# A change to a kernel

A Trainium2 kernel in raw Bass. Each change is traced through the code before it is run; then its result is given, and at the end why.

## The inputs

From the reference program:

~~~python
D_MODEL = 1024
BATCH = 1
SEQ = 256
DEPTH = 2
N_MIXERS = 2
N_A = (DEPTH + 1) // 2
N_B = DEPTH // 2
EPS = 1e-6
A_HEADS = 4
A_DQK = D_MODEL // 8
A_DV = D_MODEL // 4
A_CHUNK = 64
A_TOK = 2 * A_HEADS * A_DQK + 2 * A_HEADS * A_DV + 2 * A_HEADS
B_HEADS = 16
B_KV_HEADS = 2
B_GROUP = B_HEADS // B_KV_HEADS
B_HD = D_MODEL // 16
B_WINDOW = 128
B_BLOCK = 128
B_TOK = (B_HEADS + 2 * B_KV_HEADS) * B_HD
ROT_DIM = B_HD // 4
ROPE_THETA = 500000.0
N_MEM = 256
M_HEADS = 4
M_HD = D_MODEL // 8
M_Q = M_HEADS * M_HD
A_IN = A_TOK + M_Q
B_IN = B_TOK + M_Q
A_OUT = A_HEADS * A_DV + M_Q
B_OUT = B_HEADS * B_HD + M_Q
D_FF = 256 * ((8 * D_MODEL // 3 + 255) // 256)
DEPTH_2 = 1
CHUNK = 64
SSD_EXPAND = 2
SSD_INNER = SSD_EXPAND * D_MODEL
SSD_HEAD_DIM = 64
SSD_HEADS = SSD_INNER // SSD_HEAD_DIM
SSD_GROUPS = 4
SSD_HPG = SSD_HEADS // SSD_GROUPS
SSD_STATE = 128
SSD_CONV = 4
SSD_XBC = SSD_INNER + 2 * SSD_GROUPS * SSD_STATE
SCONV_DIM = D_MODEL
SCONV_K = 3
def setup_inputs(seed=0):
    out = dict(first_inputs(seed))
    for name, value in second_inputs(seed + 1).items():
        if name != "x":
            out[name + "_2"] = value
    return out
def setup_inputs(seed=0):
    import zlib
    import numpy as np
    out = dict(_drawn_inputs(seed))
    spreads = {}
    factors = {'mem_norm_g': 8.0,
     'ffn2_norm_g': 2.892,
     'xa_q_norm_g': 8.0,
     'xa_k_norm_g': 8.0,
     'a_h_norm_g': 3.782,
     'b_q_norm_g': 8.0,
     'b_k_norm_g': 8.0,
     'b_sinks': 200.0,
     'ssd_conv_b_2': 30.692,
     'norm_mix_w_2': 3.495,
     'd_skip_2': 57.0,
     'ssd_norm_w_2': 41.845,
     'norm_ffn_w_2': 5.353}
    for name, (base, spread) in spreads.items():
        noise = np.random.default_rng([zlib.crc32(name.encode()), seed]).standard_normal(out[name].shape)
        drawn = base * np.exp(spread * noise) if base else spread * noise
        out[name] = __import__('jax').numpy.asarray(drawn.astype(out[name].dtype))
    for name, factor in factors.items():
        out[name] = (out[name] * factor).astype(out[name].dtype)
    return out
~~~

## The kernel

This version passes the check below. Parts that the changes do not touch are left out, as marked.

~~~python
from contextlib import ExitStack
import concourse.bass as bass
import numpy as np
from concourse import mybir
F32 = mybir.dt.float32
F32R = mybir.dt.float32r
I32 = mybir.dt.int32
ALU = mybir.AluOpType
ACT = mybir.ActivationFunctionType
AXX = mybir.AxisListType.X
P = 128
T = 256
# ... lines 13 to 63 left out
def build(nc, a, out, known=None):
# ... lines 65 to 69 left out
    with ExitStack() as ctx:
# ... lines 71 to 351 left out
        def _(pool):
# ... lines 353 to 375 left out
            def mixa():
                for h in range(4):
                    pool.wait_ge(act_done, act_.at(f"A e {h}"))
                    for j, o in enumerate((0, 2 * P)):
                        blk = a_e[:, h, o:o + P]
                        pool.affine_select(out=blk, in_=blk, compare_op=ALU.is_ge, fill=0.0, base=0, pattern=[[1, P]],
                                           channel_multiplier=-1).then_inc(pool_done, pool_(f"A e {h} {j}"))
                for j in range(4):
                    pool.wait_ge(act_done, act_.at(f"A tanh {j}"))
                    og = a_o[:, 2 * j:2 * j + 2]
                    pool.tensor_scalar(og, og, 0.5, 0.5, ALU.mult, ALU.add).then_inc(pool_done, pool_(f"A gate {j}"))
            def mixb():
                for j, (t0, n) in enumerate(B_STEPS):
                    xt = b_x[:, t0:t0 + n]
                    pool.wait_ge(pe_done, pe_.at(f"B rot {j}"))
                    pool.tensor_tensor(xt, xt, wide(rope[:, 0, :], n), ALU.mult).then_inc(pool_done, pool_(f"B cos {j}"))
                    pool.wait_ge(vec_done, vec.at(f"B sin {j}"))
                    pool.wait_ge(pool_done, pool_.at(f"B cos {j}"))
                    pool.tensor_tensor(xt, xt, tiles(b_rot[:, j % 2])[:, 0:n], ALU.add).then_inc(pool_done, pool_(f"B x {j}"))
            def norm(n):
                pool.wait_ge(squared, 4 * n + 2)
                for c in range(1, 4):
                    if c > 1:
                        pool.wait_ge(squared, 4 * n + c + 1)
                        pool.wait_ge(sq_summed, 3 * n + c - 1)
                    pool.tensor_tensor(sq[:, 0], sq[:, 0], sq[:, c], ALU.add).then_inc(sq_summed, 1)
            def weigh(j):
                for h in range(4 * j, 4 * j + 4):
                    pool.wait_ge(act_done, act_.at(f"S e {h}"))
                    pool.wait_ge(vec_done, vec.at(f"S CB {h // 8}"))
                    pool.tensor_tensor(s_e[:, h % 6], s_e[:, h % 6], s_cb[:, h // 8], ALU.mult).then_inc(pool_done, pool_(f"S s {h}"))
            def gate(c):
                q, t0 = 2 * (c % 2), conv_tile(c)
                pool.wait_ge(act_done, act_.at(f"S th {c}"))
                pool.tensor_scalar(s_in[:, q:q + 2], s_in[:, q:q + 2], 1.0, None, ALU.add).then_inc(pool_done, pool_(f"S th {c}"))
# ... lines 411 to 421 stand in the diff
                        pool.wait_ge(pe_done, pe_.at(f"S zsum {i - 2}"))
                    z = s_z[:, 2 * (i % 2):2 * (i % 2) + 2]
                    pool.tensor_tensor(s_zsq[:, i % 2], z[:, 0], z[:, 1], ALU.add).then_inc(pool_done, pool_(f"S zsq {i}"))
            for name, _, _ in PHASES[:-1]:
                norm(norm_of[name][0])
                if name in ("mixa", "mixb", "ssd"):
                    {"mixa": mixa, "mixb": mixb, "ssd": ssd}[name]()
        @block.scalar
        def _(act):
            roots = [0]
            def round_(u, i=0):
                if isinstance(i, int) and u + 6 * i >= NU:
                    return
                act.wait_ge(w_landed[u % RING], 16 * (u // RING + 1) + 32 * i)
                if u >= RING:
                    act.wait_ge(w_used, u - RING + 1 + 6 * i)
                act.activation(w_hi[:, u % RING, :], w_raw[:, u % RING, :], ACT.Copy).then_inc(w_rounded, 1)
            def evacuated(u, i=0):
                act.wait_ge(drained[u % RING], fills[u] + 2 * i)
            def norm(n, gain, split=True):
                src = x if n else mem_t
                def squares():
                    for c in range(4):
                        act.activation(sq[:, c], src[:, 2 * c:2 * c + 2], ACT.Square).then_inc(squared, 1)
                if n == 1:
                    act.wait_ge(stat_done, 1)
                    act.wait_ge(x_new, 8)
                    squares()
                    act.wait_ge(w_used, U["ffn0"])
                for c in range(4):
                    act.wait_ge(x_new, 4 * n + c + 1)
                    if split:
                        for k in (2 * c, 2 * c + 1):
                            act.activation(xg_hi[:, k], src[:, k], ACT.Identity, scale=col(gain, k)).then_inc(xh_ready, 1)
                if n == 0:
                    round_(1)
                if n != 1:
                    squares()
# ... lines 460 to 613 left out
            def mixb(n, gain):
# ... lines 615 to 647 left out
                def exps(b):
                    act.wait_ge(vec_done, vec.at(f"B sink {b}"))
                    for h in range(4 * b, 4 * b + 4):
                        for blk, (lo, hi) in enumerate(BLOCKS):
                            s = b_s[:, h % 8, lo:hi]
                            act.activation(s, s, ACT.Exp, scale=b_r[:, blk, h:h + 1], bias=b_stat[:, 1, h, blk:blk + 1],
                                           accum_out=b_stat[:, 2, h, blk:blk + 1]).then_inc(act_done, act_(f"B exp {h} {blk}"))
                    st = b_stat[:, 3, 4 * b:4 * b + 4]
                    act.activation(st, st, ACT.Exp).then_inc(act_done, act_(f"B sink {b}"))
# ... lines 657 to 663 left out
                exps(0)
                turned(0)
                exps(1)
# ... lines 667 to 671 left out
                exps(2)
# ... lines 673 to 675 left out
                exps(3)
# ... lines 677 to 680 left out
            def ssd(n, gain):
# ... lines 682 to 685 left out
                root(rs_y[:, :], rs_v[:, :])
                round_(u + 4)
                act.activation(a_log, a_log, ACT.Exp).then_inc(act_done, act_("S a"))
                act.wait_ge(vec_done, vec.at("S -abs"))
                act.activation(s_dtl, s_dtl, ACT.Exp).then_inc(act_done, act_("S dt exp"))
                act.wait_ge(act_done, act_.at("S dt exp"))
                act.activation(s_dtl, s_dtl, ACT.Ln, bias=ones[0:32, 0:1]).then_inc(act_done, act_("S softplus"))
                act.preload_act_table_set(SETS["exp"])
                def tap(c):
                    q = 2 * (c % 2)
                    evacuated(U["bc"] + c)
                    for t in range(2):
                        if c > 1:
                            act.wait_ge(pool_done, pool_.at(f"S x {c - 2}"))
                        act.activation(s_cv[:, q + t], s_in[:, q + t], ACT.Identity, scale=col("conv_w3", conv_tile(c) + t),
                                       bias=col("conv_b", conv_tile(c) + t)).then_inc(act_done, act_(f"S tap {c} {t}"))
                def tanh(c):
                    q = 2 * (c % 2)
                    act.wait_ge(vec_done, vec.at(f"S tap0 {c} 1"))
                    act.activation(s_in[:, q:q + 2], s_cv[:, q:q + 2], ACT.Tanh, scale=0.5).then_inc(act_done, act_(f"S th {c}"))
                def exps(j):
                    for h in range(4 * j, 4 * j + 4):
                        if h % 2 == 0:
                            act.wait_ge(vec_done, vec.at(f"S seg {h + 1} 2"))
                            for i in (h, h + 1):
                                act.activation(s_e[:, i % 6, P:2 * P], half(i % 4 // 2, i)[:, P:], ACT.Exp,
                                               bias=bias_col[:, 64 + i:65 + i]).then_inc(act_done, act_(f"S e {i} 1"))
                        e = blocks02(h)
                        act.activation(e, e, ACT.Exp).then_inc(act_done, act_(f"S e {h}"))
                for c in range(28):
                    if c > 1:
                        round_(U["bc"] + c + 2)
# ... lines 718 to 725 stand in the diff
                        evacuated(U["z"] + i)
                        act.activation(s_zth[:, q], s_z[:, q], ACT.Tanh, scale=0.5).then_inc(act_done, act_(f"S zth {i}"))
                        z_square(i)
                    if 21 <= c < 25:
                        branch_gate(s_gate[:, c - 21], "ga", c - 21)
                    if c in (19, 23):
                        root(g_y, g_v)
                        act.preload_act_table_set(SETS["exp"])
                    if c == 21:
                        high(range(0, 8))
                    if c == 24:
                        high(range(8, 12))
                    if c >= 25:
                        branch_gate(s_gate_b[c - 25], "gb", c - 25)
                    if c == 25:
                        high(range(12, 16))
                for j in range(8):
                    round_(U["aproj"] + j + 2)
                    if j == 0:
                        branch_gate(s_gate_b[3], "gb", 3)
                u = U["sconv"]
                def conv_high(j):
                    act.wait_ge(vec_done, vec.at(f"S sy {j}"))
                    act.activation(y_hi[:, 2 * j:2 * j + 2], tiles(sc_b[:, j % 2]), ACT.Copy).then_inc(act_done, act_(f"S shi {j}"))
                for j in range(4):
                    k, q = u + 3 * j, j % 2
                    round_(k + 2)
                    if j:
                        conv_high(j - 1)
                    round_(k + 3)
                    round_(k + 4)
                    evacuated(k + 1)
# ... lines 758 to 792 left out
        def _(dve):
            roots = [0]
            def split(u, i=0):
                if isinstance(i, int) and u + 6 * i >= NU:
                    return
                s = u % RING
                dve.wait_ge(w_rounded, u + 1 + 6 * i)
                dve.tensor_tensor(w_lo[:, s, :], w_raw[:, s, :], w_hi[:, s, :].bitcast(F32),
                                  ALU.subtract).then_inc(w_split, 1)
# ... lines 802 to 1000 left out
            def mixa(n, gain, factor):
# ... lines 1002 to 1050 left out
                dve.scalar_tensor_tensor(out=g[:, GL], in0=ps[0:4, STAT, 0:T], scalar=-1.0, in1=g[:, GE], op0=ALU.mult,
                                         op1=ALU.max).then_inc(vec_done, vec("A -den"))
                dve.wait_ge(vec_done, vec.at("A -den"))
                dve.tensor_tensor(g[:, GL], ps[0:4, STAT, 0:T], g[:, GL], ALU.max).then_inc(vec_done, vec("A den"))
                dve.wait_ge(vec_done, vec.at("A den"))
                dve.reciprocal(g[:, GL], g[:, GL]).then_inc(vec_done, vec("A rden"))
                evac(a_vt[:, 6:8], u + 8)
                split(u + 11)
                evac(xq_a[:, 0:2], u + 9)
                split(u + 12)
                evac(xq_a[:, 2:4], u + 10)
                split(u + 13)
                for h in range(4):
                    dve.wait_ge(pe_done, pe_.at(f"A num {h}"))
                    dve.wait_ge(act_done, act_.at("A rden 1"))
                    dve.tensor_tensor(a_h[:, 2 * h:2 * h + 2], tiles(ps[:, h, :]), wide(a_rden[:, h]),
                                      ALU.mult).then_inc(vec_done, vec(f"A h {h}"))
                evac(a_o[:, 0:2], u + 11)
                split(u + 14)
                query_root("A")
                dve.wait_ge(pe_done, pe_.at("A hsum"))
                root(KB(28, 4), ps[:, 0:2, :].rearrange("p a b -> p (a b)"), KB(24, 4), KB(28, 4), KB(32, 4), 1.0 / T, name="A heads")
                evac(a_o[:, 2:4], u + 12)
                split(u + 15)
                mem_max("A")
                for k in range(8):
                    dve.scalar_tensor_tensor(out=a_h[:, k], in0=a_h[:, k], scalar=col("h_norm", k), in1=tiles(KB(28, 4))[:, k // 2],
                                             op0=ALU.mult, op1=ALU.mult).then_inc(vec_done, vec(f"A hn {k}"))
                def gated(j):
                    dve.wait_ge(pool_done, pool_.at(f"A gate {j}"))
                    dve.wait_ge(vec_done, vec.at(f"A hn {2 * j + 1}"))
                    dve.tensor_tensor(a_h[:, 2 * j:2 * j + 2], a_h[:, 2 * j:2 * j + 2], a_o[:, 2 * j:2 * j + 2],
# ... lines 1083 to 1092 stand in the diff
                split(v + 2)
                mem_probs("A", p_a)
                gated(3)
                low_a(3)
                split(v + 3)
                mem_low("A", 4)
                for j in range(4, 8):
                    split(v + j)
            def mixb(n, gain, factor):
                u, v = U["mixb"], U["mixb_out"]
                norm(n, gain, factor, u - 1)
                split(u + 2)
                split(u + 3)
                token_root(n)
                def sine(j):
                    t0, w = B_STEPS[j]
                    dve.wait_ge(pe_done, pe_.at(f"B rot {j}"))
                    if j > 1:
                        dve.wait_ge(pool_done, pool_.at(f"B x {j - 2}"))
                    dve.tensor_tensor(tiles(b_rot[:, j % 2])[:, 0:w], tiles(rot_bank(j)[:, 0:w * T]), wide(rope[:, 1, :], w),
                                      ALU.mult).then_inc(vec_done, vec(f"B sin {j}"))
                def window_scores(b):
                    for h in range(4 * b, 4 * b + 4):
                        dve.wait_ge(pe_done, pe_.at(f"B s {h}"))
                        if h >= 8:
                            dve.wait_ge(pe_done, pe_.at(f"B pT {h - 8}"))
                        dve.tensor_tensor(b_s[:, h % 8], ps[:, BANK["S", h], 0:384], window[:, :], ALU.add).then_inc(vec_done, vec(f"B s {h}"))
                def maxima(b):
                    for h in range(4 * b, 4 * b + 4):
                        for blk, (lo, hi) in enumerate(BLOCKS):
                            dve.wait_ge(vec_done, vec.at(f"B s {h}"))
                            dve.tensor_reduce(b_stat[:, 0, h, blk:blk + 1], b_s[:, h % 8, lo:hi], AXX, ALU.max).then_inc(vec_done, vec(f"B max {h} {blk}"))
# ... lines 1125 to 1134 left out
                def probs(b):
                    _, _, den, sk, inv = (b_stat[:, k, 4 * b:4 * b + 4] for k in range(5))
                    dve.wait_ge(act_done, act_.at(f"B sink {b}"))
                    dve.tensor_tensor(den, den, sk, ALU.add).then_inc(vec_done, vec(f"B den {b}"))
                    dve.wait_ge(vec_done, vec.at(f"B den {b}"))
                    dve.reciprocal(inv, den).then_inc(vec_done, vec(f"B inv {b}"))
                    dve.wait_ge(vec_done, vec.at(f"B inv {b}"))
                    for h in range(4 * b, 4 * b + 4):
                        for blk, (lo, hi) in enumerate(BLOCKS):
                            s = b_s[:, h % 8, lo:hi]
                            dve.tensor_scalar(s, s, b_stat[:, 4, h, blk:blk + 1], None, ALU.mult).then_inc(vec_done, vec(f"B p {h} {blk}"))
                def low(b):
                    dve.wait_ge(act_done, act_.at(f"B hi {b}"))
                    dve.tensor_tensor(y_lo[:, 2 * b:2 * b + 2], tiles(ps[:, STAT, :]), y_hi[:, 2 * b:2 * b + 2].bitcast(F32),
                                      ALU.subtract).then_inc(vec_done, vec(f"B lo {b}"))
                evac(xq_b[:, 0:2], u)
                evac(xq_b[:, 2:4], u + 1)
                split(u + 4)
                evac(b_x[:, 8:10], u + 2)
                split(u + 5)
                query_root("B")
                evac(b_x[:, 0:2], u + 3)
                mem_max("B")
                dve.wait_ge(pe_done, pe_.at("B sum"))
                root(b_ry, ps[:, STAT, T:], b_rv, b_ry, b_rt, 1.0 / B_HD)
                dve.scalar_tensor_tensor(out=b_x[:, 8], in0=b_x[:, 8], scalar=col("b_k"), in1=b_ry, op0=ALU.mult,
                                         op1=ALU.mult).then_inc(vec_done, vec("B n 0"))
                split(u + 6)
                mem_probs("B", p_b)
                evac(b_x[:, 2:4], u + 4)
                sine(0)
                split(v)
                evac(b_x[:, 4:6], u + 5)
                sine(1)
                split(v + 1)
                mem_low("B", 0)
                evac(b_x[:, 6:8], u + 6)
                sine(2)
# ... lines 1173 to 1185 stand in the diff
                probs(1)
                split(v + 3)
                low(0)
                split(v + 4)
                low(1)
# ... lines 1191 to 1198 stand in the diff
                split(v + 6)
                low(3)
                split(v + 7)
            def ssd(n, gain, factor):
                u = U["dt"]
                norm(n, gain, factor, u - 1)
                split(u + 2)
                split(u + 3)
                token_root(n)
                dve.wait_ge(w_used, u + 1)
                dve.tensor_tensor(s_dtx, ps[0:32, bank(u), 0:T], rstd[0:32, :], ALU.mult).then_inc(drained[u % RING], 1)
                dve.wait_ge(drained[u % RING], fills[u])
                dve.tensor_scalar(s_dtx, s_dtx, dt_bias, None, ALU.add).then_inc(vec_done, vec("S dt x"))
                dve.wait_ge(vec_done, vec.at("S dt x"))
                dve.scalar_tensor_tensor(out=s_dtl, in0=s_dtx, scalar=-1.0, in1=s_dtx, op0=ALU.mult, op1=ALU.min).then_inc(vec_done, vec("S -abs"))
                for e in range(2):
                    dve.tensor_scalar(d_half[64 * e:64 * e + 64], d_all[64 * e:64 * e + 64].rearrange("p (j e) -> p e j", e=2)[:, e], 0.5, None,
                                      ALU.mult).then_inc(vec_done, vec(f"S d {e}"))
                def dt_rows():
                    dve.wait_ge(act_done, act_.at("S softplus"))
                    dve.scalar_tensor_tensor(out=s_dt, in0=s_dtx, scalar=0.0, in1=s_dtl, op0=ALU.max, op1=ALU.add).then_inc(vec_done, vec("S dt"))
                    dve.wait_ge(vec_done, vec.at("S dt"))
                    dve.tensor_scalar(s_dA, s_dt, a_log, -1.0, ALU.mult, ALU.mult).then_inc(vec_done, vec("S dA"))
                    dve.tensor_scalar(s_dth, s_dt, 0.5, None, ALU.mult).then_inc(vec_done, vec("S dt half"))
                    dve.wait_ge(vec_done, vec.at("S dA"))
                    for b in range(2):
                        blk = slice(b * P, b * P + P)
                        dve.tensor_tensor_scan(s_A[:, blk], ones[0:32, 0:1].broadcast_to([32, P]), s_dA[:, blk], 0.0, ALU.mult,
                                               ALU.add).then_inc(vec_done, vec(f"S A {b}"))
                    dve.wait_ge(vec_done, vec.at("S A 1"))
                    dve.tensor_copy(select[:, :], ident[0:32, 0:32]).then_inc(vec_done, vec("S select"))
                    dve.tensor_copy(A_hi, s_A).then_inc(vec_done, vec("S A hi"))
# ... lines 1231 to 1252 left out
                def times_dt(j):
                    dve.wait_ge(pe_done, pe_.at(f"S xT {j}"))
                    for tt in range(2):
                        dst = s_xdt[:, tt, 256 * j:256 * j + 256].rearrange("p (h e) -> p h e", e=64)
                        dtc = dt_col[:, 32 * tt + 4 * j:32 * tt + 4 * j + 4].unsqueeze(2).broadcast_to([P, 4, 64])
                        dve.tensor_tensor(dst, ps[:, STAT, tt * T:tt * T + T].rearrange("p (h e) -> p h e", e=64), dtc,
                                          ALU.mult).then_inc(vec_done, vec(f"S xdt {j} {tt}"))
                def segments(j):
                    for h in range(4 * j, 4 * j + 4):
                        dve.wait_ge(pe_done, pe_.at(f"S A {h | 1}"))
                        if h > 5:
                            dve.wait_ge(pe_done, pe_.at(f"S y {h - 6}"))
                        for b in (0, 1):
                            dve.wait_ge(vec_done, vec.at("S bias_col"))
                            dve.tensor_scalar(s_e[:, h % 6, 2 * b * P:2 * b * P + P], half(h % 4 // 2, h)[:, b * P:b * P + P],
                                              bias_col[:, 32 * b + h:32 * b + h + 1], 0.0, ALU.add, ALU.min).then_inc(vec_done, vec(f"S seg {h} {2 * b}"))
                def skip(j):
                    for t in range(2):
                        k = 2 * j + t
                        dve.wait_ge(pe_done, pe_.at(f"S y {4 * j + 3}"))
                        dve.scalar_tensor_tensor(out=s_x[:, k], in0=s_x[:, k], scalar=d_half[:, k:k + 1], in1=ps[:, 2 + j % 2, t * T:t * T + T],
                                                 op0=ALU.mult, op1=ALU.add).then_inc(vec_done, vec(f"S y {k}"))
                def gate_z(i):
                    z = s_z[:, 2 * (i % 2):2 * (i % 2) + 2]
                    dve.wait_ge(act_done, act_.at(f"S zth {i}"))
                    dve.scalar_tensor_tensor(out=z, in0=s_zth[:, 2 * (i % 2):2 * (i % 2) + 2], scalar=1.0, in1=z, op0=ALU.add,
                                             op1=ALU.mult).then_inc(vec_done, vec(f"S z {i}"))
                    dve.wait_ge(vec_done, vec.at(f"S z {i}"))
                    dve.wait_ge(vec_done, vec.at(f"S y {2 * i + 1}"))
                    dve.tensor_tensor(s_x[:, 2 * i:2 * i + 2], s_x[:, 2 * i:2 * i + 2], z, ALU.mult).then_inc(vec_done, vec(f"S yz {i}"))
                def group_root(i):
                    dve.wait_ge(pe_done, pe_.at(f"S zsum {4 * i + 3}"))
                    root(g_y, ps[:, STAT if i == 0 else 1, :], g_v, g_y, g_t, 1.0 / 512, 4 * EPS)
                def normed(ks):
                    for k in ks:
                        dve.scalar_tensor_tensor(out=s_x[:, k], in0=s_x[:, k], scalar=col("ssd_norm", k), in1=tiles(g_y)[:, k // 4 % 2],
                                                 op0=ALU.mult, op1=ALU.mult).then_inc(vec_done, vec(f"S yn {k}"))
                def lows(ks):
                    for k in ks:
                        dve.wait_ge(act_done, act_.at(f"S hi {k}"))
                        dve.tensor_tensor(y_lo[:, k], s_x[:, k], y_hi[:, k].bitcast(F32), ALU.subtract).then_inc(vec_done, vec(f"S lo {k}"))
                for c in range(28):
                    if c:
                        split(U["bc"] + c + 2)
                    if 1 <= c <= 12:
                        taps(c - 1)
                    if c == 1:
                        dt_rows()
                    if c == 4:
                        dve.wait_ge(pe_done, pe_.at("S cols"))
                        dve.tensor_copy(dt_col, ps[:, STAT, 0:64]).then_inc(vec_done, vec("S dt_col"))
                        dve.tensor_copy(bias_col, ps[:, STAT, 64:160]).then_inc(vec_done, vec("S bias_col"))
                    if c in (6, 7):
                        for g in (2 * c - 12, 2 * c - 11):
# ... lines 1307 to 1317 stand in the diff
                        group_root((c - 19) // 4)
                    if c == 21:
                        normed(range(0, 8))
                    if c == 22:
                        lows(range(0, 4))
                    if c == 24:
                        normed(range(8, 12))
                        lows(range(4, 6))
                    if c == 25:
                        normed(range(12, 16))
                        lows(range(6, 8))
                    if c > 25:
                        lows(range(4 * c - 96, 4 * c - 92))
                    if c < 12:
                        evac_conv(c)
                    elif c < 20:
                        dve.wait_ge(pool_done, pool_.at(f"S zsq {c - 14}" if c > 13 else f"S x {c - 2}"))
                        evac(s_z[:, 2 * (c % 2):2 * (c % 2) + 2], U["z"] + c - 12)
                    elif c < 24:
                        evac(tiles(s_gate[:, c - 20]), U["ga"] + c - 20)
                    else:
                        dve.wait_ge(pool_done, pool_.at("S zsq 7"))
                        evac(s_gate_b[c - 24], U["gb"] + c - 24)
                for j in range(4):
                    k = U["aproj"] + 2 * j
                    split(k + 2)
                    split(k + 3)
                    dve.wait_ge(w_used, k + 2)
                    dve.wait_ge(act_done, act_.at(f"S ga {j}"))
                    dve.scalar_tensor_tensor(out=s_merged[:, 2 * j:2 * j + 2], in0=tiles(s_gate[:, j]), scalar=1.0, in1=tiles(ps[:, bank(k), :]),
                                             op0=ALU.add, op1=ALU.mult).then_inc(drained[k % RING], 1)
                u = U["sconv"]
# ... lines 1350 to 1402 left out
            def low_a(j):
                dve.wait_ge(act_done, act_.at(f"A hi {j}"))
                dve.tensor_tensor(y_lo[:, 2 * j:2 * j + 2], a_h[:, 2 * j:2 * j + 2], y_hi[:, 2 * j:2 * j + 2].bitcast(F32),
                                  ALU.subtract).then_inc(vec_done, vec(f"A lo {j}"))
# ... lines 1407 to 1437 left out
        def _(pe):
# ... lines 1439 to 1642 left out
            def mixb(n):
# ... lines 1644 to 1654 left out
                def scores(b):
                    pe.wait_ge(pool_done, pool_.at(f"B x {b + 1}"))
                    if b == 0:
                        pe.wait_ge(act_done, act_.at("B kx"))
                    for h in range(4 * b, 4 * b + 4):
                        bank_free("S", h)
                        e = h % 2
                        half_ = slice(64 * e, 64 * e + 64)
                        keys = b_x[half_, 8] if h // 8 == e else b_kx[half_, :]
                        q = b_x[half_, h // 2]
                        o = ps[:, BANK["S", h], :]
                        pe.matmul(o[:, 0:P], q[:, 0:P], keys[:, 0:P], start=True, stop=True)
                        pe.matmul(o[:, P:384], q[:, P:], keys, start=True, stop=True).then_inc(pe_done, pe_(f"B s {h}"))
# ... lines 1668 to 1699 left out
                    d_unit(v + j, y0=2 * k if k >= 0 else 8 + 2 * j, start=j == 0, norm=n + 1 if j == 5 else None)
                g_unit(u, norm=n)
                g_unit(u + 1)
                stat(n)
                g_unit(u + 2)
                evacuated(u)
                query_sums("B", xsq_b)
                g_unit(u + 3)
                mem_scores("B", xq_b)
                pe.wait_ge(vec_done, vec.at("B m max 0"))
                pe.wait_ge(act_done, act_.at("B sq 0"))
                pe.matmul(ps[:, STAT, T:], block_ones[:, :], b_sqk, start=True, stop=True).then_inc(pe_done, pe_("B sum"))
                g_unit(u + 4)
                mem_turn("B", p_b, 0, lambda: None)
                pair(0)
                g_unit(u + 5)
                mem_out("B", pt_b, 0)
                pair(1)
                pe.wait_ge(pool_done, pool_.at("B x 0"))
                for kt in range(2):
                    pe.transpose(ps[:, STAT, kt * P:kt * P + P], b_x[:, 9, kt * P:kt * P + P], ident[:, :])
                pe.matmul(ps[:, STAT, T:], swap[:, :], b_x[:, 8], start=True, stop=True).then_inc(pe_done, pe_("B k v"))
                g_unit(u + 6)
                pair(2)
                pair(3)
                scores(0)
                pair(4)
                for t in range(8):
                    pe.wait_ge(act_done, act_.at(f"B sq {t // 2 + 1}"))
                    last = pe.matmul(ps[0:16, STAT, 0:T], pair_rows[:, 16 - 2 * t:32 - 2 * t], b_sq_tiles[:, t], start=t == 0, stop=t == 7)
                last.then_inc(pe_done, pe_("B qsum"))
                pe.wait_ge(vec_done, vec.at("B qsum"))
# ... lines 1732 to 1740 stand in the diff
                turn_probs(1)
                values(1)
                scores(2)
                scores(3)
                out_unit(2)
                out_unit(3)
                for b in (2, 3):
                    turn_probs(b)
                    values(b)
                    out_unit(b + 2)
            def ssd(n):
                g_unit(U["dt"], offs=(0,), norm=n)
                def columns():
                    pe.wait_ge(vec_done, vec.at("S cross"))
                    for k, r in enumerate((s_dth[:, 0:P], s_dth[:, P:], s_nA[:, 0:P], s_nA[:, P:], s_cross[:, 0:P])):
                        last = pe.transpose(ps[:, STAT, 32 * k:32 * k + 32], r, ident[0:32, 0:32])
                    last.then_inc(pe_done, pe_("S cols"))
                def products(half_):
                    pe.wait_ge(pool_done, pool_.at(f"S x {2 + half_}"))
                    for g in (2 * half_, 2 * half_ + 1):
                        b, c = s_x[:, 16 + g], s_x[:, 20 + g]
                        pe.matmul(ps[:, g, 0:T], b[:, 0:P], c, start=True, stop=True)
                        pe.matmul(ps[:, g, T:384], b[:, P:], c[:, P:], start=True, stop=True).then_inc(pe_done, pe_(f"S CB {g}"))
                def x_turned(j):
                    pe.wait_ge(pool_done, pool_.at(f"S x {j + 4}"))
                    pe.wait_ge(vec_done, vec.at(f"S xdt {j - 1} 1" if j else "S bias_col"))
                    for tt in range(2):
                        for t in range(2):
                            last = pe.transpose(ps[:, STAT, tt * T + t * P:tt * T + t * P + P], s_x[:, 2 * j + t, tt * P:tt * P + P], ident[:, :])
                    last.then_inc(pe_done, pe_(f"S xT {j}"))
                def decays(j):
                    for h in range(4 * j, 4 * j + 4):
                        if j:
                            pe.wait_ge(act_done, act_.at(f"S e {(h - 4) | 1} 1"))
                        else:
                            pe.wait_ge(vec_done, vec.at("S CB 1"))
                        pick = select[:, h:h + 1].broadcast_to([32, P])
                        pe.matmul(half(h % 4 // 2, h), pick, A_hi, start=True, stop=False, skip_group_check=True)
                        pe.matmul(half(h % 4 // 2, h), pick, A_lo, start=False, stop=True, skip_group_check=True).then_inc(pe_done, pe_(f"S A {h}"))
                def scan(j):
                    if j < 2:
                        pe.wait_ge(vec_done, vec.at("S CB 3"))
                    else:
                        pe.wait_ge(vec_done, vec.at(f"S y {2 * j - 3}"))
                    pe.wait_ge(vec_done, vec.at(f"S xdt {j} 1"))
                    for h in range(4 * j, 4 * j + 4):
                        pe.wait_ge(pool_done, pool_.at(f"S s {h}"))
                        e, t = h % 2, h % 4 // 2
                        o = ps[64 * e:64 * e + 64, 2 + j % 2, t * T:t * T + T]
                        w = s_e[:, h % 6]
                        pe.matmul(o, s_xdt[:, 0, 64 * h:64 * h + 64], w[:, 0:T], start=True, stop=False, skip_group_check=True)
                        pe.matmul(o[:, P:], s_xdt[:, 1, 64 * h:64 * h + 64], w[:, T:], start=False, stop=True,
                                  skip_group_check=True).then_inc(pe_done, pe_(f"S y {h}"))
                def z_sum(i):
                    if i == 0:
                        pe.wait_ge(vec_done, vec.at("S xdt 7 1"))
                    if i == 4:
                        pe.wait_ge(act_done, act_.at("S e 31 1"))
                    pe.wait_ge(pool_done, pool_.at(f"S zsq {i}"))
                    pe.matmul(half(STAT if i < 4 else 1, i // 2), ones[:, :], s_zsq[:, i % 2], start=i % 2 == 0,
                              stop=i % 2 == 1, skip_group_check=True).then_inc(pe_done, pe_(f"S zsum {i}"))
                for c in range(20):
                    g_unit(U["bc"] + c)
                    if c == 0:
                        stat(n)
                    if c == 3:
# ... lines 1807 to 1823 stand in the diff
                    k = U["aproj"] + 2 * j
                    pe.wait_ge(vec_done, vec.at("S lo 7"))
                    g_unit(k, X=(y_hi, y_lo))
                    pe.wait_ge(vec_done, vec.at("S lo 15"))
                    g_unit(k + 1, X=(y_hi, y_lo), kt0=8, into=k, opens=False)
                for j in range(12):
                    g_unit(U["sconv"] + j)
                for j in range(4):
                    g_unit(U["sproj"] + j, X=(y_hi, y_lo), ready=lambda k: pe.wait_ge(vec_done, vec.at(f"S slo {k // 2}")))
                for j in range(4):
                    pe.wait_ge(vec_done, vec.at(f"S mlo {j}"))
                    d_unit(U["w_o"] + j, Y=(xg_hi, xg_lo), y0=2 * j, start=j == 0, norm=n + 1 if j == 3 else None)
            pe.wait_ge(pool_done, pool_.at("ident"))
            pe.wait_ge(gain_loaded, 16)
            pe.transpose(ps[:, STAT, 0:8], rows[0:8, 0, :], ident[0:8, 0:8]).then_inc(pe_done, pe_("mem gain"))
            pe.wait_ge(mem_loaded, 16)
            turn(memin, 0)
            for name, _, _ in PHASES:
                n = norm_of[name][0]
                if name.startswith("ffn"):
                    ffn(int(name[3:]), n)
                elif name != "final":
                    {"mem": mem, "mixa": mixa, "mixb": mixb, "ssd": ssd}[name](n)
            for k in range(DT):
                pe.wait_ge(vec_done, vec.at(f"x gain {k}"))
                for tt in range(2):
                    last = pe.transpose(ps[:, 2 * tt + k // 4, (k % 4) * P:(k % 4) * P + P], x_gain[:, k, tt * P:tt * P + P], ident[:, :])
            last.then_inc(pe_done, pe_("out"))
            pe.wait_ge(squared, 4 * norm_of["final"][0] + 4)
            for tt in range(2):
                for k in range(DT):
                    last = pe.matmul(ps[:, STAT, tt:tt + 1], tiles(sq[:, k // 2])[:, k % 2, tt * P:tt * P + P], ones[:, 0:1],
# ... lines 1856 to 1876 left out
~~~

## The check

Each version is built for the chip and then run in the instruction-level simulator with its race detector on. The run must end, and the outputs must be finite and agree with the reference within bounds. A version can fail by a data race, a semaphore race, a deadlock, NaN or inf, wrong values, a read of memory that it has not written, or a refusal by the build. The simulator fills memory that was never written with NaN and refuses most reads of bytes that still belong to an earlier tile. The race detector takes semaphore waits and drains, with what follows from them, as order. Queue order serves between TensorE's matmuls and transposes, except in the row-tile case below; on another engine it does not order a compute instruction's write after an earlier compute instruction's read, whatever the distance. It also counts as data races, when nothing orders them, two engines on one PSUM bank and 32-partition quadrant, reads included; two matmuls from different row tiles of one tiling mode into one bank and quadrant; and two Pool instructions in which different Q7 cores both read or both write the same 16 partitions, the cores being counted from each operand's start partition. A wait on an engine's compute instruction covers its earlier compute instructions. Most reads of SBUF or PSUM bytes last written under another tensor's name are refused, padding included.

## Change 1, to the kernel above

~~~diff
--- before.py
+++ after.py
@@ -411,11 +411,11 @@
                 pool.wait_ge(pool_done, pool_.at(f"S th {c}"))
                 pool.tensor_tensor(s_x[:, t0:t0 + 2], s_in[:, q:q + 2], s_cv[:, q:q + 2], ALU.mult).then_inc(pool_done, pool_(f"S x {c}"))
             def ssd():
-                for c in range(14):
+                for c in range(15):
                     if c < 12:
                         gate(c)
-                    if c > 5:
-                        weigh(c - 6)
+                    if c > 6:
+                        weigh(c - 7)
                 for i in range(8):
                     pool.wait_ge(act_done, act_.at(f"S zsq {i}"))
                     if i > 1:
@@ -718,8 +718,8 @@
                     if 1 <= c <= 12:
                         tap(c - 1)
                         tanh(c - 1)
-                    if 7 <= c < 15:
-                        exps(c - 7)
+                    if 8 <= c < 16:
+                        exps(c - 8)
                     if 13 <= c < 21:
                         i = c - 13
                         q = slice(2 * (i % 2), 2 * (i % 2) + 2)
@@ -1083,10 +1083,10 @@
                                       ALU.mult).then_inc(vec_done, vec(f"A y {j}"))
                 gated(0)
                 gated(1)
+                low_a(0)
+                low_a(1)
                 evac(a_o[:, 4:6], u + 13)
                 split(u + 16)
-                low_a(0)
-                low_a(1)
                 gated(2)
                 low_a(2)
                 evac(a_o[:, 6:8], u + 14)
@@ -1173,13 +1173,13 @@
                 sine(3)
                 window_scores(0)
                 sine(4)
-                split(v + 2)
                 dve.wait_ge(pe_done, pe_.at("B qsum"))
                 dve.tensor_copy(b_rows, ps[0:16, STAT, 0:T]).then_inc(vec_done, vec("B qsum"))
                 dve.wait_ge(pe_done, pe_.at("B qcol"))
                 q_v, q_t = b_rvt[:, 0:32], b_rvt[:, 32:64]
                 root(b_r[:, :, :].rearrange("p a b -> p (a b)"), ps[:, STAT, T:T + 32], q_v, b_r[:, :, :].rearrange("p a b -> p (a b)"), q_t, 1.0 / B_HD)
                 maxima(0)
+                split(v + 2)
                 window_scores(1)
                 probs(0)
                 maxima(1)
@@ -1191,8 +1191,8 @@
                 window_scores(2)
                 window_scores(3)
                 maxima(2)
+                probs(2)
                 split(v + 5)
-                probs(2)
                 maxima(3)
                 low(2)
                 probs(3)
@@ -1307,11 +1307,11 @@
                             dve.wait_ge(pe_done, pe_.at(f"S CB {g}"))
                             dve.scalar_tensor_tensor(out=s_cb[:, g], in0=ps[:, g, 0:384], scalar=0.25, in1=mask[:, :], op0=ALU.mult,
                                                      op1=ALU.mult).then_inc(vec_done, vec(f"S CB {g}"))
-                    if 7 <= c < 15:
-                        segments(c - 7)
-                        times_dt(c - 7)
                     if 8 <= c < 16:
-                        skip(c - 8)
+                        segments(c - 8)
+                        times_dt(c - 8)
+                    if 9 <= c < 17:
+                        skip(c - 9)
                     if 13 <= c < 21:
                         gate_z(c - 13)
                     if c in (19, 23):
@@ -1732,9 +1732,9 @@
                 for tt in range(2):
                     last = pe.transpose(ps[:, STAT, T + 16 * tt:T + 16 * tt + 16], b_rows[:, tt * P:tt * P + P], ident[0:16, 0:16])
                 last.then_inc(pe_done, pe_("B qcol"))
-                scores(1)
                 pe.wait_ge(vec_done, vec.at("B sin 4"))
                 out_unit(0)
+                scores(1)
                 turn_probs(0)
                 values(0)
                 out_unit(1)
@@ -1807,17 +1807,17 @@
                         columns()
                     if c in (5, 6):
                         products(c - 5)
-                    if 6 <= c < 14:
-                        x_turned(c - 6)
-                        decays(c - 6)
                     if 7 <= c < 15:
-                        scan(c - 7)
-                    if c > 13:
-                        z_sum(c - 14)
+                        x_turned(c - 7)
+                        decays(c - 7)
+                    if 8 <= c < 16:
+                        scan(c - 8)
+                    if c > 14:
+                        z_sum(c - 15)
                 for j in range(4):
                     g_unit(U["ga"] + j)
-                    if j < 2:
-                        z_sum(6 + j)
+                    if j < 3:
+                        z_sum(5 + j)
                 for j in range(4):
                     g_unit(U["gb"] + j)
                 for j in range(4):
~~~

### Trace

1. Hunks in order.
- Pool `ssd`: loop 14 to 15 trips; `weigh(c - 7)` for c > 6. Touches `s_e` slots, `s_cb`, counter `pool_done`, and the position of the `S zsq` block.
- ACT `ssd`: `exps` runs at c 8..15 instead of 7..14. Touches `s_e`, banks 0/1 through `half`, `act_done`.
- DVE `mixa`: `low_a(0)`, `low_a(1)` before `evac(a_o[:, 4:6], u + 13)` and `split(u + 16)`. Touches `y_lo`, the g bank, `drained`, `w_split`.
- DVE `mixb`: `split(v + 2)` moves after `maxima(0)`.
- DVE `mixb`: `probs(2)` moves before `split(v + 5)`.
- DVE `ssd`: `segments`/`times_dt` at c 8..15, `skip` at c 9..16.
- PE `mixb`: `scores(1)` after the `B sin 4` wait and `out_unit(0)`.
- PE `ssd`: `x_turned`/`decays` at c 7..14, `scan` at c 8..15, `z_sum` 0..4 at c 15..19 and 5..7 in the `ga` loop.

2. Pool loop by hand. c=0..6: `gate(0)`..`gate(6)`. c=7: `gate(7)`, `weigh(0)`. c=11: `gate(11)`, `weigh(4)`. c=12: `weigh(5)`. c=14: `weigh(7)`. All of j=0..7 is covered once. The `zsq` loop follows, so on this in-order queue `S zsq 0` stands after `weigh(7)`, as it did before the change.

3. ACT and DVE pairing. `exps(j)` waits `vec.at(f"S seg {h + 1} 2")`. `segments(j)` is on DVE at c=j+8 and `exps(j)` on ACT at c=j+8. For j=0, DVE waits `S A 1` from PE `decays(0)` at PE c=7. That needs `S CB 1`, from DVE c=6. This closes for the first trip.

4. Slots of `s_e`: h=6 reuses slot 0, and `segments` waits `S y 0`. `scan(0)` on PE at c=8 waits `S s 0` from `weigh(0)`, fed by `exps(0)` at ACT c=8 and `segments(0)` at DVE c=8. `segments(1)` at DVE c=9 also needs `S y 1` for h=7. All producers stand earlier or at a matching trip, and `times_dt(0)` at DVE c=8 gives `S xdt 0 1` for `scan(0)`. No cycle here.

5. `skip(j)` at c=j+9 waits `S y {4j+3}` from `scan(j)` at PE c=j+8. `gate_z(0)` at c=13 waits `S y 1`, from `skip(0)` at c=9. Last: `gate_z(7)` at c=20 waits `S y 15`, from `skip(7)` at c=16. In order.

6. DVE evacuation of the conv and z tiles. The line is `dve.wait_ge(pool_done, pool_.at(f"S zsq {c - 14}" if c > 13 else f"S x {c - 2}"))` for 12 <= c < 20.
- c=12 waits `S x 10`: Pool `gate(10)` comes after `weigh(2)` (Pool c=9), which needs `segments(2)` at DVE c=10. Earlier, fine.
- c=13 waits `S x 11`: Pool `gate(11)` comes after `weigh(3)` (Pool c=10), which needs `segments(3)` at DVE c=11. Fine.
- c=14 waits `S zsq 0`. Does everything in front of `S zsq 0` on Pool depend only on DVE work already issued?

7. Following `S zsq 0`: Pool must first pass `weigh(7)`, whose first wait is `pool.wait_ge(act_done, act_.at(f"S e {h}"))` with h=28. ACT issues `S e 28` in `exps(7)`, which now runs at ACT c=15 and first waits `vec.at("S seg 29 2")`. DVE issues `S seg 29 2` in `segments(7)`. The new line `if 8 <= c < 16: segments(c - 8)` puts that at DVE c=15. DVE is still at c=14, at the wait for `S zsq 0`. The chain is DVE c=14 → Pool zsq 0 → Pool weigh(7) → ACT S e 28 → DVE S seg 29 2 → DVE c=15.

8. Could another increment satisfy the wait? `pool_done` counts Pool's named instructions in order, and the target `S zsq 0` lies beyond `S s 28`..`S s 31`. None of those four can be issued, so the count cannot reach it. The old order had `segments(7)` at c=14, placed in the trip body above the `elif c < 20` evacuation, so the wait was met after it. The Trainium skill's architecture overview says each engine runs its own instruction stream and meets the others only through semaphores. DVE therefore cannot reach `segments(7)` past its own blocked wait.

9. ACT confirms the stall: at c=15 it runs `exps(7)` before the `zth` for i=2. Nothing in it can release DVE. PE at c=15 comes to `scan(7)`, waiting on `S s 28`, or stops earlier at a bank not drained. Every queue stops.

10. PE `z_sum` shift. `z_sum(0)` at c=15 waits `S xdt 7 1`, so STAT is free of the transposes. `z_sum(4)` waits `S e 31 1` before bank 1. `group_root(0)` at DVE c=19 waits `S zsum 3` (PE c=18), and `group_root(1)` at c=23 waits `S zsum 7`, in the third `ga` unit. Taken apart from step 7, these close.

11. `mixa`: `low_a(0)` waits `A hi 0`. The suspicion is that ACT might issue a tanh needing `evacuated(u + 13)` before `A hi 0`. The ACT order there is left out, so this stays undecided. The data operands `a_h` tiles 0..3 and `y_hi` do not depend on `a_o[:, 4:6]`.

12. `mixb`: `split(v + 2)` waits only for rounding, and its first printed PE consumer is `out_unit(2)`, after `scores(3)`. `out_unit(0)` uses unit v, split after `sine(0)`. `window_scores(1)` waits for `scores(1)`, which follows `out_unit(0)`; `B sin 4` comes from `sine(4)`, ahead of it on DVE. `probs(2)` waits `B sink 2` from `exps(2)`, fed by `maxima(2)` above it, and unit v+5 is first read after `turn_probs(3)`. The printed lines show no cycle; bank tables and `d_unit` are left out.

13. Weighing: the cycle in step 7 rests entirely on printed lines and holds on every schedule. The mixa question is only possible. The remaining moves close as far as they are printed. The forecast is a deadlock in the `ssd` phase, with DVE held at c=14 on `S zsq 0` while Pool, ACT and PE wait on `segments(7)`.

Verdict before the run: it deadlocks (chance of passing: 2 in 100).

### Result

The version deadlocked.

~~~text
DeadlockException: Deadlock detected!
simulate(): machine quiescent with 15 timeline(s) still parked — deadlock:
  Core 0: ACT waits for DVE, DVE waits for PL, PL waits for ACT.
  The program has branches, so an instruction said to be still to come may never run.
  Core 0: ACT is stuck at I-2219 (Activation, kernel.py:711): vec_done (Sem128) is 39
~~~

## Trying a fix

Step 7 found it. ACT, stuck at line 711 inside `exps(7)`, wants `S seg 29 2`. DVE waits at c=14 for `S zsq 0`; PL holds that behind `weigh(7)`, which waits for ACT. `S zsq 0` must precede `weigh(7)` on Pool; this keeps every shifted trip.

~~~diff
--- before.py
+++ after.py
@@ -412,5 +412,5 @@
                 pool.tensor_tensor(s_x[:, t0:t0 + 2], s_in[:, q:q + 2], s_cv[:, q:q + 2], ALU.mult).then_inc(pool_done, pool_(f"S x {c}"))
             def ssd():
-                for c in range(15):
+                for c in range(14):
                     if c < 12:
                         gate(c)
@@ -423,4 +423,6 @@
                     z = s_z[:, 2 * (i % 2):2 * (i % 2) + 2]
                     pool.tensor_tensor(s_zsq[:, i % 2], z[:, 0], z[:, 1], ALU.add).then_inc(pool_done, pool_(f"S zsq {i}"))
+                    if i == 0:
+                        weigh(7)
             for name, _, _ in PHASES[:-1]:
                 norm(norm_of[name][0])
~~~

`S zsq 0` now needs ACT only up to trip 13 and `weigh(6)`, so DVE leaves c=14 and issues `segments(7)`. `S zsq 1` follows `weigh(7)`, whose segments precede the wait at c=15. All eight `weigh` calls remain. The new risk is that `s_zsq` shares bytes with something that only the waits of `weigh(7)` protected; its layout is left out. ACT's trip 13 could not have waited for `weigh(7)` before either, so this is unlikely. Chance of passing: 85 in 100.

The patched version passed the check.

The run confirms that the cycle is gone in the simulator; the patched version was not run on a chip. The patch cures the fault, keeps every shifted trip and only sets `weigh(7)` behind `S zsq 0`. "must precede" is too strong: `segments(7)` ahead of DVE's wait would also break the cycle. `weigh(6)` still needs ACT's trip 14, fed above that wait. The `s_zsq` layout was guessed at. No hunk is proven alone.

## Why change 1 failed

The rule comes from the code: each engine issues its queue in order, so a wait blocks all that follows, its own release included. Before the change `segments(7)` ran at c=14, above DVE's wait for `S zsq 0`, and that protected these lines. A chip would hang too: the waits are unsatisfiable, which the Trainium skill's page on debugging hangs gives as a usual cause.

The trace in hindsight. The forecast was right. Step 7 decided it; step 6 cleared c=12 and c=13, and step 8 ruled out the count being reached another way. Step 9 is wrong in one detail: `scan(7)` waits for `S xdt 7 1` before `S s 28`, and that comes from `times_dt(7)` at DVE c=15, behind the same blocked wait, so PE cannot get as far as the wait on `S s 28`. The cycle does not rest on it.

Step 11 rested on left-out ACT lines, and step 12 partly on left-out bank tables and `d_unit`. The patched version keeps both the `low_a` and the `mixb` moves, so it settles those doubts, as well as the `z_sum` shift of step 10, as far as the simulator goes.

To carry over. When a pipeline stage is moved later on several in-order engines, recheck every wait whose target stands on another queue behind any trip of the shifted stage, and follow that trip's producers back to the queue that holds the wait: they must stand ahead of it there.
